# A change to a kernel

A Trainium2 kernel in Tile. Each change is traced through the code before it is run; then its result is given, and at the end why.

## The inputs

From the reference program:

~~~python
D_MODEL = 1024
BATCH = 1
SEQ = 2048
DEPTH = 1
CHUNK = 64
EPS = 1e-6
GDN_HEADS = 4
GDN_DK = 128
GDN_DV = 128
GDN_CONV = 4
GDN_QK = GDN_HEADS * GDN_DK
GDN_W = GDN_HEADS * GDN_DV
MLSTM_HEADS = 4
MLSTM_DH = 64
MLSTM_CONV = 4
MLSTM_W = MLSTM_HEADS * MLSTM_DH
S5_GROUPS = 16
S5_GROUP_CH = 16
S5_STATE = 64
S5_W = S5_GROUPS * S5_GROUP_CH
D_MIX = GDN_W + MLSTM_W + S5_W
D_FF = 2816
FFN_CONV = 3
IN_SPLITS = (GDN_QK, GDN_QK, GDN_W, GDN_W, GDN_HEADS, GDN_HEADS,
             MLSTM_W, MLSTM_W, MLSTM_W, MLSTM_W, MLSTM_HEADS, MLSTM_HEADS,
             S5_W)
D_IN = sum(IN_SPLITS)
kernel_name = 'hybrid_gdn_mlstm_s5_parallel_heads'
_first_inputs = setup_inputs
_narrow_inputs = setup_inputs
~~~

The reference program's inputs, by name, type and shape:

~~~text
x: float32 [1, 2048, 1024]
norm1_w: float32 [1, 1024]
w_in: float32 [1, 1024, 3344]
gdn_conv_w: float32 [1, 4, 1536]
gdn_a_log: float32 [1, 4]
gdn_dt_bias: float32 [1, 4]
gdn_norm_w: float32 [1, 128]
mlstm_conv_w: float32 [1, 4, 512]
mlstm_i_bias: float32 [1, 4]
mlstm_f_bias: float32 [1, 4]
mlstm_norm_w: float32 [1, 64]
s5_lam_re: float32 [1, 16, 64]
s5_lam_im: float32 [1, 16, 64]
s5_log_step: float32 [1, 16, 64]
s5_b_re: float32 [1, 16, 64, 16]
s5_b_im: float32 [1, 16, 64, 16]
s5_c_re: float32 [1, 16, 16, 64]
s5_c_im: float32 [1, 16, 16, 64]
s5_d: float32 [1, 256]
s5_w_glu: float32 [1, 256, 256]
w_out: float32 [1, 1024, 1024]
norm2_w: float32 [1, 1024]
w_up: float32 [1, 1024, 5632]
ffn_conv_w: float32 [1, 3, 5632]
ffn_conv_b: float32 [1, 5632]
w_down: float32 [1, 2816, 1024]
final_norm_w: float32 [1024]
~~~

## The kernel

This version passes the check below. Parts that the changes do not touch are left out, as marked.

~~~python
from contextlib import ExitStack
import concourse.bass as bass
import concourse.tile as tile
from concourse import mybir
from concourse._compat import with_exitstack
F32 = mybir.dt.float32
F32R = mybir.dt.float32r
I32 = mybir.dt.int32
AF = mybir.ActivationFunctionType
ALU = mybir.AluOpType
AX = mybir.AxisListType
SB = bass.MemoryType.SB
PSUM = bass.MemoryType.PSUM
DRAM = bass.MemoryType.DRAM
P = 128
L = 2048
DM = 1024
KD = DM // P
BT = 512
NB = L // BT
NCB = BT // P
H = 4
# ... lines 23 to 37 left out
class Clock:
# ... lines 39 to 41 left out
    def __init__(self):
        self.free = {e: 0.0 for e in ("T", "V", "A", "G", "S", "dge", "dma")}
# ... lines 44 to 50 left out
    def cost(self, e, op, out, kw):
        if e == "T":
# ... lines 53 to 55 left out
            return n / 2400 + 0.0025 if kw["rhs"].dtype == F32R else n * 4 / 2400 + max(0, P - n) * 8e-4
        n = max(self.size(a) for a in (out, kw.get("in_"), kw.get("in0")) if a is not None)
        if e == "V":
            return n / 960 + (0.13 if op == "scalar_tensor_tensor" and n > 64 else 0.07)
        if e == "G":
            return n / 476 + 0.15
        c = n / 1200 + 0.09
        t = self.TABLES.get(kw["func"])
        if t and t != self.table:
            self.table = t
            c += 1.28
        return c
    ALL = ((0, 1 << 40),)
    def span(self, ap):
        if ap.space != SB:
            return ap.tensor.name, self.ALL
        dims = sorted((s, n) for s, n in ap.ap[1:] if n > 1 and s)
        size = 1
        while dims and (dims[0][0] <= size or len(dims) > 1 or dims[0][1] > 4):
            s, n = dims.pop(0)
            size += (n - 1) * s
        lo = ap.offset % ap.ap[0][0]
        s, n = dims[0] if dims else (0, 1)
        return ap.tensor.name, tuple((lo + i * s, lo + i * s + size) for i in range(n))
    def after(self, log, span, own, other):
        name, rs = span
        t = 0.0
        for k, (end, by) in log.get(name, {}).items():
# ... lines 84 to 90 stand in the diff
        turns = [self.span(v) for v in ins if v.space == PSUM]
        ins = [self.span(v) for v in ins]
        t = self.free[e]
        for a in ins:
            t = max(t, self.after(self.wr, a, {e: self.DRAIN[e]}, self.SEM))
        for a in turns:
            t = max(t, self.after(self.rd, a, {e: -1.0}, self.SEM))
# ... lines 98 to 103 stand in the diff
            n = out.shape[0] * self.size(out) * 4
            self.free["dma"] = max(self.free["dma"], self.free["dge"]) + n / 360e3
            end = self.free["dma"] + 1.6
        else:
            c = self.cost(e, op, out, kw)
            if e == "T":
                c += min(c, max(0.0, self.cold - t))
            end = self.free[e] = t + c
        for name, rs in ins:
            d = self.rd.setdefault(name, {})
            if end > d.get(rs, (0.0, e))[0]:
                d[rs] = (end, e)
        for name, rs in outs:
            for log in (self.wr, self.rd):
                d = log.setdefault(name, {})
                for k in [k for k in d if all(any(lo <= a and b <= hi for lo, hi in rs) for a, b in k)]:
                    del d[k]
            self.wr[name][rs] = (end, e)
    def last(self, name):
        return max([0.0] + [v[0] for log in (self.wr, self.rd) for v in log.get(name, {}).values()])
    def tile(self, key, bufs, t):
        q = self.slots.setdefault(key, [])
        if len(q) >= bufs:
            self.rd[t.tensor.name] = {self.ALL: (self.last(q[-bufs]), None)}
        q.append(t.tensor.name)
    def slot(self, tag, bufs):
        q = self.slots.get(tag, [])
        return self.last(q[-bufs]) + self.SEM if len(q) >= bufs else 0.0
    def written(self, ap):
        return self.after(self.wr, self.span(ap), {"T": 0.0}, self.SEM)
# ... lines 134 to 142 stand in the diff
class Pool:
    def __init__(self, clock, pool, name):
        self.clock, self.pool, self.name = clock, pool, name
    def tile(self, shape, dtype, **kw):
        t = self.pool.tile(shape, dtype, **kw)
        if "tag" in kw:
            self.clock.tile(kw["tag"], kw.get("bufs", 1), t)
        return t
class Side:
    def __init__(self, gen):
        self.gen, self.needs = gen, ()
class Hybrid:
    def __init__(self, ctx, tc, ins, cst, out, dbg=None):
        self.ctx, self.tc, self.nc = ctx, tc, tc.nc
        self.ins, self.cst_d, self.out = ins, cst, out
        self.dbg = dbg or {}
        self.clock = Clock()
        self.V, self.A, self.G, self.T, self.S = (
            Engine(self.clock, k, e) for k, e in zip("VAGTS", (tc.nc.vector, tc.nc.scalar, tc.nc.gpsimd,
                                                               tc.nc.tensor, tc.nc.sync)))
    def pool(self, name, side=None, space=None, ctx=None):
        kw = {}
        if side is not None:
            kw["side"] = side
        if space is not None:
            kw["space"] = space
        else:
            kw["reuse_waits"] = "tile"
        p = (ctx or self.ctx).enter_context(self.tc.tile_pool(name=name, bufs=1, **kw))
        return Pool(self.clock, p, "ps" if space == PSUM else name)
    def rsqrt(self, y, x, t):
        V = self.V
        V.tensor_scalar(out=y.bitcast(I32), in0=x.bitcast(I32), scalar1=1, scalar2=None,
                        op0=ALU.logical_shift_right)
        V.tensor_scalar(out=y.bitcast(I32), in0=y.bitcast(I32), scalar1=-1, scalar2=0x5F3759DF,
                        op0=ALU.mult, op1=ALU.add)
        for _ in range(3):
            V.tensor_tensor(out=t, in0=y, in1=y, op=ALU.mult)
            V.scalar_tensor_tensor(out=t, in0=t, scalar=-0.5, in1=x, op0=ALU.mult, op1=ALU.mult)
            V.scalar_tensor_tensor(out=y, in0=t, scalar=1.5, in1=y, op0=ALU.add, op1=ALU.mult)
    def exp(self, y, x, n, r, q, i):
        V = self.V
        V.tensor_scalar(out=y, in0=x, scalar1=-88.0, scalar2=88.0, op0=ALU.max, op1=ALU.min)
        V.tensor_scalar(out=n, in0=y, scalar1=1.4426950408889634, scalar2=MAGIC, op0=ALU.mult, op1=ALU.add)
        V.tensor_scalar(out=n, in0=n, scalar1=MAGIC, scalar2=None, op0=ALU.subtract)
        V.scalar_tensor_tensor(out=r, in0=n, scalar=-0.693359375, in1=y, op0=ALU.mult, op1=ALU.add)
        V.scalar_tensor_tensor(out=r, in0=n, scalar=2.12194440e-4, in1=r, op0=ALU.mult, op1=ALU.add)
        V.tensor_scalar(out=q, in0=r, scalar1=1.0 / 5040, scalar2=None, op0=ALU.mult)
        for c in (1.0 / 720, 1.0 / 120, 1.0 / 24, 1.0 / 6, 0.5, 1.0):
# ... lines 192 to 203 stand in the diff
        nc, ins, V, A, S, cp = self.nc, self.ins, self.V, self.A, self.S, self.const
        rows = cp.tile([P, P], F32, name="rows", tag="rows", bufs=1)
        V.memset(rows, 0.0)
        S.dma_start(out=rows[0:8, :], in_=ins["norm1_w"].rearrange("o (k p) -> (o k) p", p=P))
        S.dma_start(out=rows[8:16, :], in_=ins["norm2_w"].rearrange("o (k p) -> (o k) p", p=P))
        S.dma_start(out=rows[16:64, :], in_=ins["gdn_conv_w"].rearrange("o t (i p) -> (o t i) p", p=P))
        S.dma_start(out=rows[64:80, :], in_=ins["mlstm_conv_w"].rearrange("o t (i p) -> (o t i) p", p=P))
        S.dma_start(out=rows[80:81, :], in_=ins["gdn_norm_w"])
        for e in range(2):
            S.dma_start(out=rows[81:82, e * 64:(e + 1) * 64], in_=ins["mlstm_norm_w"])
        S.dma_start(out=rows[82:84, :], in_=ins["s5_d"].rearrange("o (k p) -> (o k) p", p=P))
        for _ in range(2):
            self.w_load()
        cst = self.tp.tile([P, C_N - 1, P], F32, name="cst")
        S.dma_start(out=cst, in_=self.cst_d[1:].rearrange("c p f -> p c f"))
        self.cst = [self.ident] + [cst[:, i, :] for i in range(C_N - 1)]
        self.upm = [None] + [self.cst[C_UP + i // 2][:, 64 * (i % 2):64 * (i % 2) + 64] for i in range(NM - 1)]
        self.x_first()
        par = self.par = cp.tile([P, P], F32, name="par")
        tp = self.ps.tile([P, 512], F32, tag="sd", bufs=3, name="tp")
        self.T.transpose(out=tp[:, 0:P], in_=rows, identity=self.ident)
        A.activation(out=par, in_=tp[:, 0:P], func=AF.Copy)
        self.n1w = [par[:, k:k + 1] for k in range(8)]
        self.n2w = [par[:, 8 + k:9 + k] for k in range(8)]
        self.gcw = [[par[:, 16 + t * 12 + i:17 + t * 12 + i] for t in range(4)] for i in range(12)]
# ... lines 229 to 238 left out
        S.dma_start(out=self.gb[:, 4:8], in_=ins["gdn_dt_bias"].to_broadcast([P, 4]))
        S.dma_start(out=self.gb[:, 8:12], in_=ins["mlstm_i_bias"].to_broadcast([P, 4]))
        S.dma_start(out=self.gb[:, 12:16], in_=ins["mlstm_f_bias"].to_broadcast([P, 4]))
        self.al = cp.tile([P, 4], F32, name="al")
        S.dma_start(out=self.al, in_=ins["gdn_a_log"].to_broadcast([P, 4]))
# ... lines 244 to 259 left out
    def ffn_params(self):
        T, A, S, ins = self.T, self.A, self.S, self.ins
        yield 30.0
        for j in range(4):
            r = self.const.tile([P, P], F32, tag="rows", bufs=1, name="rows")
            src = ins["ffn_conv_w"][0, j] if j < 3 else ins["ffn_conv_b"][0]
# ... lines 266 to 268 left out
            ps = self.ps.tile([P, 512], F32, tag="sd", bufs=3, name="psr")
            T.transpose(out=ps[:, 0:P], in_=r, identity=self.ident)
# ... lines 271 to 276 left out
        self.T.matmul(out=out, lhsT=lh, rhs=rh, start=start, stop=False)
        self.T.matmul(out=out, lhsT=lh, rhs=rl, start=False, stop=False)
        self.T.matmul(out=out, lhsT=ll, rhs=rh, start=False, stop=stop)
# ... lines 280 to 283 left out
    def phase_a_pools(self):
# ... lines 285 to 294 left out
        w_in = self.w_in = self.ins["w_in"][0]
        self.w_order = [c for b in range(NB) for _, _, c in self.ops_a(b)]
        self.w_raw, self.w_rdy = [], []
        self.w_next = self.w_two = 0
# ... lines 299 to 332 left out
    def w_split(self):
        while self.w_raw:
            yield self.w_raw[0], lambda: len(self.w_rdy) + self.w_two < 2, "wh", "wl"
            w = self.w_raw.pop(0)
            hi = self.wp.tile([P, KD, P], F32R, tag="wh", bufs=3, name="wh")
            lo = self.wp.tile([P, KD, P], F32R, tag="wl", bufs=3, name="wl")
# ... lines 339 to 341 left out
    def x_load(self, i):
        xt = self.xp.tile([P, DM], F32, tag="x", bufs=4, name="xt")
        self.S.dma_start(out=xt, in_=self.ins["x"][0, i * P:(i + 1) * P, :])
# ... lines 345 to 384 left out
    def to_channels(self, xs, k, wcol, hi, lo, psum):
        ps = self.ps.tile([P, 4, P], F32, tag=psum[0], bufs=psum[1], name="psx")
        for j, x in enumerate(xs):
            self.T.transpose(out=ps[:, j, :], in_=x[:, k * P:(k + 1) * P], identity=self.ident)
# ... lines 389 to 404 left out
        yield from prod
    def h_tiles(self):
        return ([self.hp.tile([P, BT], F32R, tag=f"hh{k}", name="hh") for k in range(KD)],
                [self.hp.tile([P, BT], F32R, tag=f"hl{k}", name="hl") for k in range(KD)])
    def norm_next(self, b, n):
        hi, lo = [], []
        self.hN = (hi, lo)
        tags = [f"b{n % 3}" if k in (0, 2, 4) else "sd" for k in range(KD)]
        yield lambda: self.xdone >= b and self.drained >= n - 2
        yield tuple(self.xq)
        for k in range(KD):
            yield tags[k], lambda: self.kdone > k
            hi.append(self.hp.tile([P, BT], F32R, tag=f"hh{k}", name="hh"))
            lo.append(self.hp.tile([P, BT], F32R, tag=f"hl{k}", name="hl"))
            self.to_channels(self.xq, k, self.n1w[k], hi[k], lo[k], (tags[k], self.bufs[tags[k]]))
        self.xq = []
        if b < NB - 1:
            self.add_side(self.x_prep(b + 1))
    def proj_next(self, ps, wh, wl):
        hi, lo = self.hT = self.hN
        yield lambda: len(lo) > 4
        for k in range(KD):
            yield lambda: len(lo) > k
            yield lo[k]
            self.mm(ps, (wh[:, k, :], wl[:, k, :], hi[k], lo[k]), k == 0, k == KD - 1)
    def last_two(self, b, n, ops, take, follow):
# ... lines 431 to 439 stand in the diff
            for p in pr:
                yield next(p[3])
            self.kdone = k + 1
        self.w_two = 0
        for kind, i, ps, g in pr:
            for _ in g:
                pass
            follow(kind, i, ps)
    def proj(self, ps, wh, wl):
        hi, lo = self.hT
        yield from self.mm3(ps, [(wh[:, k, :], wl[:, k, :], hi[k], lo[k]) for k in range(KD)])
    def post(self, steps):
        i = self.posts
        self.posts += 1
        yield lambda: self.posted >= i - 1
        yield from steps
        self.posted += 1
    def halo_sums(self):
        V = self.V
        if self.hblock == 1:
            for t in range(3):
                V.tensor_copy(out=self.htap[:, t, 0:12], in_=self.par[:, 16 + t * 12:28 + t * 12])
                V.tensor_copy(out=self.htap[:, t, 12:16], in_=self.par[:, 64 + t * 4:68 + t * 4])
        tap = lambda t, n: self.htap[:, t, :].unsqueeze(2).to_broadcast([P, 16, n])
        V.tensor_tensor(out=self.hcon, in0=self.halo, in1=tap(0, 3), op=ALU.mult)
        for t, n in ((1, 2), (2, 1)):
            V.tensor_tensor(out=self.htmp[:, :, 0:n], in0=self.halo[:, :, t:3], in1=tap(t, n), op=ALU.mult)
            V.tensor_tensor(out=self.hcon[:, :, 0:n], in0=self.hcon[:, :, 0:n], in1=self.htmp[:, :, 0:n], op=ALU.add)
    def conv4(self, b, ps, ci, taps, out):
        V, A = self.V, self.A
        yield "acc"
# ... lines 471 to 473 left out
        acc = self.cv.tile([P, BT], F32, tag="acc", bufs=3, name="acc")
        A.activation(out=acc, in_=ps, func=AF.Copy, scale=taps[3])
        if b + 1 < NB:
            A.activation(out=self.halo[:, ci, :], in_=ps[:, BT - 3:BT], func=AF.Copy)
        yield acc
        for d in (1, 2, 3):
            V.scalar_tensor_tensor(out=acc[:, d:BT], in0=ps[:, 0:BT - d], scalar=taps[3 - d], in1=acc[:, d:BT],
                                   op0=ALU.mult, op1=ALU.add)
        if b:
            V.tensor_tensor(out=acc[:, 0:3], in0=acc[:, 0:3], in1=self.hcon[:, ci, :], op=ALU.add)
        self.drained += 1
        yield acc
        for o, sl in out:
            A.activation(out=o, in_=acc[sl, :], func=AF.Silu)
    def follow(self, b, kind, i, ps, st):
# ... lines 489 to 503 left out
        if kind in "gu":
            yield "acc"
            t = self.cv.tile([P, BT], F32, tag="acc", bufs=3, name="gu")
# ... lines 507 to 539 left out
        unit = {"m": m}
        for h in range(H):
            unit.update({"0123"[h]: qkv[h], "abcd"[h]: z[h]})
        return sum((unit[c] for c in ORDER[b]), ops)
    def main_a(self):
        self.posts = self.posted = self.drained = self.hblock = n = 0
        for b in range(NB):
            st = {"tiles": [[] for _ in range(H)], "z": [[] for _ in range(H)]}
            def take(kind, i, n):
                if kind == "q":
                    yield lambda: len(self.gdn_live) < 4
                if kind in "qz":
                    yield lambda: self.y_done > b * H + i - (Q_BUFS if kind == "q" else Z_BUFS)
                if kind == "mq" and i == 0:
                    yield lambda: not self.ml_busy
                    self.ml_busy = True
                    for nm in ("mk", "mv", "mo"):
                        st[nm] = self.mp.tile([P, 2, BT], F32, tag=nm, name=nm)
                yield lambda: self.w_rdy
                w = self.w_rdy.pop(0)
                if n == 0:
                    yield lambda: self.xdone >= b
                    yield tuple(self.xq)
                if b and kind == "g":
                    yield lambda: len(self.hN[1]) > 4
                tag = f"b{n % 3}"
# ... lines 566 to 571 stand in the diff
            ops = [op[:2] for op in self.ops_a(b)]
            last = ops[-2:] if b < NB - 1 else []
            for kind, i in ops[:len(ops) - len(last)]:
                w, ps = yield from take(kind, i, n)
                if kind == "g":
                    yield from self.norm1(n, ps, w) if b == 0 else self.proj_next(ps, *w)
                else:
                    yield from self.proj(ps, *w)
                n += 1
                follow(kind, i, ps)
            if last:
                yield from self.last_two(b, n, last, take, follow)
                n += 2
    def decay(self):
        w = [self.const.tile([P, 4], F32, name=f"sw{i}") for i in range(3)]
        wi = self.const.tile([P, 4], I32, name="swi")
        self.exp(self.na, self.al, w[0], w[1], w[2], wi)
        self.V.tensor_scalar(out=self.na, in0=self.na, scalar1=-1.0, scalar2=None, op0=ALU.mult)
    def gates(self, b, gs, gt):
        V, A, S, T = self.V, self.A, self.S, self.T
        gp = self.tp
        yield gs, "sd"
        pt = self.ps.tile([P, NCB, P], F32, tag="sd", bufs=3, name="pt")
        for c in range(NCB):
            T.transpose(out=pt[:, c, :], in_=gs[:, c * P:(c + 1) * P], identity=self.ident)
        gt["s"] = True
# ... lines 598 to 634 left out
        pc = self.ps.tile([P, 512], F32, tag="sd", bufs=3, name="pc")
        T.matmul(out=pc[:, 0:32], lhsT=self.cst[C_TRI], rhs=gf, start=True, stop=True)
        T.matmul(out=pc[:, 32:48], lhsT=self.ones, rhs=gf[:, 16:32], start=True, stop=True)
# ... lines 638 to 651 left out
        pr = self.ps.tile([P, 512], F32, tag="sd", bufs=3, name="pr")
        T.transpose(out=pr[0:64, 0:P], in_=R, identity=self.ident)
# ... lines 654 to 663 left out
        pq = self.ps.tile([P, 512], F32, tag="sd", bufs=3, name="pq")
        T.transpose(out=pq[:, 0:P], in_=rows, identity=self.ident)
# ... lines 666 to 668 left out
    def gdn(self, b, h, tiles, gz, gt):
        V, A, G, T, S = self.V, self.A, self.G, self.T, self.S
# ... lines 671 to 674 left out
        sh = [P, NCB, P]
        cs = lambda t, c: t[:, c * P:(c + 1) * P]
        c3 = lambda t: t.rearrange("p (c t) -> p c t", c=NCB)
        big = lambda nm, bufs=2: gp.tile(sh, F32, tag="g_" + nm, bufs=bufs, name="g_" + nm)
        sm = lambda nm, n=NCB: gp.tile([P, n], F32, tag="s_" + nm, bufs=3, name="s_" + nm)
        side = lambda nm: self.ps.tile(sh, F32, tag="sd", bufs=3, name="sd_" + nm)
        hside = lambda nm: side(nm).rearrange("p c t -> p (c t)")[:, 0:256].rearrange("p (c t) -> p c t", c=NCB)
        bcol = lambda a: a.unsqueeze(2).to_broadcast(sh)
        mask = lambda m: self.cst[m].unsqueeze(1).to_broadcast(sh)
        gc = gt["gc"][:, h * NCB:(h + 1) * NCB]
        E = big("E")
        S.dma_start(out=E, in_=self.gr_d[b][h * NCB:(h + 1) * NCB, :].unsqueeze(0).to_broadcast(sh))
# ... lines 687 to 690 left out
        for c in range(NCB):
            T.transpose(out=pk[:, c, :], in_=cs(kT, c), identity=self.ident)
# ... lines 693 to 707 left out
        kdec = big("kdec", 3)
        V.tensor_tensor(out=kdec, in0=pk, in1=bcol(e3), op=ALU.mult)
        yield qT, "sd"
        pq = side("q")
        for c in range(NCB):
            T.transpose(out=pq[:, c, :], in_=cs(qT, c), identity=self.ident)
# ... lines 714 to 729 left out
        c1, b2, nc2 = sm("c1"), sm("b2"), sm("nc2")
        V.tensor_tensor(out=c1, in0=gt["beta"][:, h, :], in1=rk, op=ALU.mult)
        V.tensor_tensor(out=b2, in0=c1, in1=rk, op=ALU.mult)
        M = D
        for c in range(NCB):
            V.scalar_tensor_tensor(out=M[:, c, :], in0=gk[:, c, :], scalar=b2[:, c:c + 1], in1=D[:, c, :],
# ... lines 736 to 744 left out
        V.scalar_tensor_tensor(out=nc2, in0=b2, scalar=-1.0, in1=egc, op0=ALU.mult, op1=ALU.mult)
# ... lines 746 to 753 left out
        for c in range(NCB):
            T.transpose(out=pv[:, c, :], in_=cs(vT, c), identity=self.ident)
        V.tensor_tensor(out=Ti, in0=mask(C_ID), in1=Ti, op=ALU.subtract)
        vb = c3(vT)
        V.tensor_tensor(out=vb, in0=pv, in1=bcol(c1), op=ALU.mult)
# ... lines 759 to 761 left out
        for c in range(NCB):
            T.transpose(out=pt[:, c, :], in_=Ti[:, c, :], identity=self.ident)
        A.activation(out=Vi, in_=pt, func=AF.Copy)
        yield M, Vi, "sd"
        for lev in range(1, NM):
# ... lines 767 to 774 left out
                         start=True, stop=True)
            W = gp.tile([P, NCB, 64], F32, tag="g_W", bufs=2, name="g_W")
            V.tensor_tensor(out=W, in0=pw, in1=self.upm[lev].unsqueeze(1).to_broadcast([P, NCB, 64]),
                            op=ALU.mult)
            if lev > 1:
                A.activation(out=half(Ti, 0), in_=half(pt, 0), func=AF.Copy)
            yield W, Ti, "sd"
            p1 = hside("p1")
            for c in range(NCB):
                T.matmul(out=p1[:, c, :], lhsT=Ti[:, c, :], rhs=W[:, c, :], start=True, stop=True)
            V.tensor_tensor(out=half(Vi, 1), in0=half(Vi, 1), in1=flat(p1), op=ALU.subtract)
            yield Vi, "sd"
            pt = side("pt")
            for c in range(NCB):
                T.transpose(out=pt[:, c, :], in_=Vi[:, c, :], identity=self.ident)
        yield "sd"
        pw = hside("pw")
        for c in range(NCB):
            T.matmul(out=pw[:, c, :], lhsT=M[:, c, :], rhs=Vi[:, c, 64:128], start=True, stop=True)
        A.activation(out=Ti[:, :, 0:64], in_=pt[:, :, 0:64], func=AF.Copy)
        W = gp.tile([P, NCB, 64], F32, tag="g_W", bufs=2, name="g_W")
        V.tensor_copy(out=W, in_=pw)
        yield W, Ti, "sd"
        p1 = side("p1")
        for c in range(NCB):
            T.matmul(out=p1[0:64, c, 0:64], lhsT=Ti[:, c, 0:64], rhs=W[:, c, :], start=True, stop=True)
# ... lines 801 to 811 stand in the diff
                                   op0=ALU.mult, op1=ALU.add)
            yield vb[:, c, :]
            T.matmul(out=p[:, 1, :], lhsT=Vi[:, c, :], rhs=vb[:, c, :], start=True, stop=True)
            A.activation(out=vb[:, c, :], in_=p[:, 1, :], func=AF.Copy)
            yield vb[:, c, :]
            T.matmul(out=p[:, 2, :], lhsT=kdec[:, c, :], rhs=vb[:, c, :], start=True, stop=True)
            S1 = kdec[:, c, :] if c + 1 < NCB else gp.tile([P, P], F32, tag=f"S{h}", bufs=2, name="S")
            V.scalar_tensor_tensor(out=S1, in0=states[c], scalar=gl[:, c:c + 1], in1=p[:, 2, :],
                                   op0=ALU.mult, op1=ALU.add)
            states.append(S1)
            yield S1
        self.Sst[h] = states.pop()
        self.seq_done[n % 2] += 1
        yield qd, "sd"
        po = side("o")
        for c in range(NCB):
            T.matmul(out=po[:, c, :], lhsT=qd[:, c, :], rhs=states[c], start=True, stop=False)
            T.matmul(out=po[:, c, :], lhsT=AT[:, c, :], rhs=vb[:, c, :], start=False, stop=True)
        self.gdn_live.remove(self.cur)
        self.misc.append(self.cur)
        so, t4 = sm("so"), sm("t4")
        junk = mkj()
        for c in range(NCB):
            A.activation(out=junk, in_=po[:, c, :], func=AF.Square, accum_out=so[:, c:c + 1])
        V.tensor_tensor(out=so, in0=so, in1=rq, op=ALU.mult)
        V.tensor_tensor(out=so, in0=so, in1=rq, op=ALU.mult)
# ... lines 838 to 845 left out
        for c in range(NCB):
            T.transpose(out=pt[:, c, :], in_=qd[:, c, :], identity=self.ident)
# ... lines 848 to 852 left out
    def mlstm(self, b, kT, vT, og, gt):
        V, A, G, T, S = self.V, self.A, self.G, self.T, self.S
        mp = self.mp
        tl = lambda nm, s, bufs=1: mp.tile(s, F32, tag="m_" + nm, bufs=bufs, name="m_" + nm)
        sh = [P, H, P]
        s1 = tl("s1", [P, 16])
        def rows(c):
            t = tl("Mr", sh, 2)
            S.dma_start(out=t, in_=self.cr_d[b][c * H:(c + 1) * H, :].unsqueeze(0).to_broadcast(sh))
# ... lines 862 to 864 left out
        for c in range(NCB):
# ... lines 866 to 870 left out
            pk = self.ps.tile([P, 512], F32, tag="sd", bufs=3, name="pk")
            for j in range(2):
                T.transpose(out=pk[:, j * P:(j + 1) * P], in_=kT[:, j, cc], identity=self.ident)
                T.transpose(out=pk[:, 256 + j * P:256 + (j + 1) * P], in_=vT[:, j, cc], identity=self.ident)
            yield "sd"
            mst = self.mst
            V.tensor_tensor(out=Mr, in0=Mr, in1=mst.unsqueeze(2).to_broadcast(sh), op=ALU.max)
# ... lines 878 to 892 left out
            Dm = tl("Dm", sh)
# ... lines 894 to 902 left out
            pg = self.ps.tile(sh, F32, tag="sd", bufs=3, name="pg")
# ... lines 904 to 908 left out
            pi = self.ps.tile([P, 512], F32, tag="sd", bufs=3, name="pi")
# ... lines 910 to 917 left out
            pn = self.ps.tile([P, 512], F32, tag="sd", bufs=3, name="pn")
# ... lines 919 to 922 left out
            pu = self.ps.tile([P, 512], F32, tag="sd", bufs=3, name="pu")
# ... lines 924 to 941 left out
            sq = tl("wk", [P, H, 64])
            G.tensor_tensor(out=sq.rearrange("p (j e) d -> p j e d", e=2), in0=Hc, in1=Hc, op=ALU.mult)
            V.tensor_reduce(out=s1[:, hc], in_=sq, axis=AX.X, op=ALU.add)
# ... lines 945 to 953 left out
        for j in range(2):
            yield "sd"
            pt = self.ps.tile([P, NCB, P], F32, tag="sd", bufs=3, name="pty")
            for c in range(NCB):
                T.transpose(out=pt[:, c, :], in_=vT[:, j, c * P:(c + 1) * P], identity=self.ident)
# ... lines 959 to 965 left out
    def s5_setup(self, pool):
        V, A, G, T, S, ins = self.V, self.A, self.G, self.T, self.S, self.ins
# ... lines 968 to 977 left out
        for i, nm in enumerate(("s5_lam_re", "s5_lam_im", "s5_log_step")):
            for e in range(2):
                S.dma_start(out=rows[16 * i:16 * i + 16, 64 * e:64 * e + 64], in_=ins[nm][0])
        ctk = lambda nm: pool.tile([P, 4, P], F32, tag="t_ctk", bufs=2, name=nm)
        ct = ctk("t_ct")
        for i in range(2):
            for j, (a, b) in enumerate((("s5_c_re", "s5_c_im"), ("s5_c_im", "s5_c_re"))):
                t = ct[:, 2 * i + j, :]
                src = lambda n: ins[n][0, 8 * i:8 * i + 8].rearrange("g j p -> (g j) p")
# ... lines 987 to 990 left out
        for t, (a, b) in ((B1, ("s5_b_re", "s5_b_im")), (B2, ("s5_b_im", "s5_b_re"))):
            S.dma_start(out=t[0:64], in_=ins[a][0].rearrange("g p h -> p g h"))
            S.dma_start(out=t[64:128], in_=ins[b][0].rearrange("g p h -> p g h"))
        V.tensor_scalar(out=B2[0:64], in0=B2[0:64], scalar1=-1.0, scalar2=None, op0=M)
        yield rows, ct, "sd"
        pp = self.ps.tile([P, 512], F32, tag="sd", bufs=3, name="pp")
        T.transpose(out=pp[:, 0:P], in_=rows, identity=self.ident)
        pc = self.ps.tile([P, 4, P], F32, tag="sd", bufs=3, name="pc")
        for i in range(4):
            T.transpose(out=pc[:, i, :], in_=ct[:, i, :], identity=self.ident)
# ... lines 1001 to 1096 left out
        for q0 in range(0, NG, NQ):
# ... lines 1098 to 1112 left out
            for g0 in range(0, NQ, 4):
                yield IT, CA, "sd"
                pi = self.ps.tile([P, 4, P], F32, tag="sd", bufs=3, name="pi")
                pk = self.ps.tile([P, 4, P], F32, tag="sd", bufs=3, name="pk")
                for g in range(g0, g0 + 4):
                    T.transpose(out=pi[:, g - g0, :], in_=IT[:, g].rearrange("p t h -> p (t h)"), identity=self.ident)
# ... lines 1119 to 1144 left out
        for i in range(2):
# ... lines 1146 to 1151 left out
            while k <= 16:
# ... lines 1153 to 1176 left out
    def s5_run(self, ep, n0, N, QG):
        V, A, G, T, S = self.V, self.A, self.G, self.T, self.S
# ... lines 1179 to 1181 left out
        NI = -(-W // 16)
# ... lines 1183 to 1195 left out
        for g0 in range(0, 16, QG):
            U, inj, rot = nxt
            toep, ca = table("toep", 1, P, self.toep_d, g0), table("ca", 1, P, self.ca_d, g0)
            yield rot, "e_X"
            Cr, Sr, x1, x2, Z, X = [tl(nm, 1, NI * 16) for nm in ("Cr", "Sr", "x1", "x2", "Z", "X")]
            i0 = n0 // 16
            sq = [P, NI, 16]
            for g in range(QG):
                v = lambda t: t[:, g, :].rearrange("p (i j) -> p i j", j=16)
                hi = [rot[:, g, 32 + 16 * e + i0:32 + 16 * e + i0 + NI].unsqueeze(2).to_broadcast(sq)
                      for e in range(2)]
                lo = [rot[:, g, 16 * e:16 + 16 * e].unsqueeze(1).to_broadcast(sq) for e in range(2)]
# ... lines 1208 to 1214 left out
            pi = self.ps.tile([P, QG, N], F32, tag="sd", bufs=3, name="pi")
# ... lines 1216 to 1239 left out
            py = self.ps.tile([P, QG, N], F32, tag="sd", bufs=3, name="py")
# ... lines 1241 to 1247 left out
    def s5_glu(self, ep):
        V, A, T, S = self.V, self.A, self.T, self.S
        NH = 128
        wg = ep.tile([P, 2, 256], F32, name="wg")
        S.dma_start(out=wg, in_=self.ins["s5_w_glu"][0].rearrange("(k p) c -> p k c", p=P))
# ... lines 1253 to 1272 left out
                    pz = self.ps.tile([P, 4, NH], F32, tag="sd", bufs=3, name="pz")
# ... lines 1274 to 1284 left out
    def s5_part(self, parts):
        yield lambda: not self.s5_busy
        self.s5_busy = True
        for part, args in parts:
            c = ExitStack()
            yield from part(self.pool("s5e", ctx=c), *args)
            c.close()
        self.s5_busy = False
    def w_out_load(self, wo, st):
        raw = []
        def load(k):
            w = st.tile([P, DM], F32, tag="o_w", bufs=2, name="o_w")
            self.S.dma_start(out=w, in_=self.ins["w_out"][0, k * P:(k + 1) * P, :])
# ... lines 1298 to 1300 left out
        for k in range(KD):
            yield raw[0]
            w = raw.pop(0)
            wh = wo.tile([P, DM], F32R, name=f"woh{k}")
            wl = wo.tile([P, DM], F32R, name=f"wol{k}")
            self.A.activation(out=wh, in_=w, func=AF.Copy)
            (self.V if k % 2 else self.G).tensor_tensor(out=wl, in0=w, in1=f32(wh), op=ALU.subtract)
            self.wout.append((wh, wl))
            if k + 2 < KD:
                load(k + 2)
    def out_prod(self, xs, y):
        yh, yl = y
        for c in range(2):
            tag = "big"
            if tag not in self.bufs:
                self.n_out += 1
                tag = f"b{self.n_out % 3}"
            yield yl, tag
            ps = self.ps.tile([P, 512], F32, tag=tag, bufs=self.bufs[tag], name="pso")
            cc = slice(c * 512, (c + 1) * 512)
            for k in range(KD):
                yield lambda: len(self.wout) > k
                wh, wl = self.wout[k]
                yield wl
                self.mm(ps, (yh[:, k, :], yl[:, k, :], wh[:, cc], wl[:, cc]), k == 0, k == KD - 1)
            yield lambda: xs
            x = xs[0][0][:, cc]
            self.V.tensor_tensor(out=x, in0=x, in1=ps, op=ALU.add)
        return xs.pop(0)
    def mixed(self):
        return self.y_done == NB * H and self.ml_done == NB and len(self.wout) == KD
    def ffn_pools(self):
        self.wctx.close()
        self.lctx.close()
        self.pctx.close()
        self.ps = self.pool("ps2", space=PSUM)
        self.bufs = {"big": 5, "sd": 3, "y": 1, "yh": 2, "yl": 2}
        self.bq = self.operands(self.pool("kp", ctx=self.rctx), 5)
        self.fw = self.pool("fw", ctx=self.rctx)
        self.op = self.pool("op", ctx=self.octx)
        self.ffn_plan()
        self.add_side(self.first_build())
    def out_proj(self):
        S, A, oe, n = self.S, self.A, self.oe, L // P
        ys, xs = [], []
        read, free = set(), set()
        self.early = None
        def y_ahead():
            for i in range(n):
                yield lambda: i < 2 or i - 2 in read
                yield (lambda: self.y_done >= (i // NCB + 1) * H and self.ml_done > i // NCB), "y"
                y = oe.tile([P, KD, P], F32, tag="y", bufs=1, name="y")
                S.dma_start(out=y, in_=self.y_d[:, i * P:(i + 1) * P].rearrange("(k p) t -> p k t", p=P))
                yield y, "yh", "yl"
                yh, yl = [oe.tile([P, KD, P], F32R, tag=nm, bufs=2, name=nm) for nm in ("yh", "yl")]
                self.split(yh, yl, y)
                ys.append((yh, yl))
        def x_ahead():
            for i in range(n):
                yield lambda: i == 0 or i - 1 in free or self.early is not None
                if self.early is None:
                    x = oe.tile([P, DM], F32, tag="xe", bufs=1, name="xe")
                else:
# ... lines 1364 to 1366 left out
                    yield lambda: i - 2 < self.early or i - 2 in free
                    x = self.op.tile([P, DM], F32, tag="o_x", bufs=2, name="o_x")
                S.dma_start(out=x, in_=self.ins["x"][0, i * P:(i + 1) * P, :])
                xs.append((x, self.early is not None))
        def after(i, x, late, junk):
# ... lines 1372 to 1382 left out
            free.add(i)
        def again(e):
            yield lambda: e == 0 or e - 1 in free
# ... lines 1386 to 1406 left out
    def norm2(self, i, x, r):
        self.A.activation(out=x, in_=x, func=AF.Copy, scale=r)
        for j in range(0, KD, 4):
            yield x, "sd"
            ps = self.ps.tile([P, 4, P], F32, tag="sd", bufs=3, name="psx")
            for k in range(4):
                self.T.transpose(out=ps[:, k, :], in_=x[:, (j + k) * P:(j + k + 1) * P], identity=self.ident)
# ... lines 1414 to 1457 left out
    def last_norm(self):
# ... lines 1459 to 1465 left out
        for j in range(0, KD, 4):
            yield x, 2.0, "sd"
            ps = self.ps.tile([P, 4, P], F32, tag="sd", bufs=3, name="psx")
            for k in range(4):
                self.T.transpose(out=ps[:, k, :], in_=x[:, (j + k) * P:(j + k + 1) * P], identity=self.ident)
# ... lines 1471 to 1484 left out
    def ffn_plan(self):
# ... lines 1486 to 1493 left out
                self.loads += [("M", hf * HALF + q * BT)] + [("D", m) for m in range(MF)]
        self.raws, self.parts, self.ring = [], [], NPART
        self.built = False
        self.freed, self.sums, self.later = 0, None, []
        self.raw_mids = [], {}
        self.next_load = self.next_split = self.done_split = 0
        for _ in range(NRAW):
            self.raw_load()
    def raw_load(self):
        if not self.loads:
            return
        kind, m = self.loads.pop(0)
        t = self.fw.tile([P, KD, P], F32, tag="f_wr", bufs=NRAW, name="f_wr")
        if kind == "M":
            self.S.dma_start(out=t.rearrange("p (m k) c -> p m (k c)", m=2),
                             in_=self.mid_d[0:2, :, m:m + BT].rearrange("m p t -> p m t"))
        elif kind == "U":
            self.S.dma_start(out=t, in_=self.ins["w_up"][0][:, m * P:(m + 1) * P].rearrange("(k p) c -> p k c", p=P))
        else:
            self.S.dma_start(out=t.rearrange("p k c -> p (k c)"), in_=self.ins["w_down"][0][m * P:(m + 1) * P, :])
        self.raws.append(t)
    def split_part(self, w, e=None):
        hi, lo = [self.fq.tile([P, 4, P], F32R, tag="f_" + nm, bufs=NPART, name="f_" + nm) for nm in ("ph", "pl")]
        self.A.activation(out=hi, in_=w, func=AF.Copy)
        (e or self.G).tensor_tensor(out=lo, in0=w, in1=f32(hi), op=ALU.subtract)
# ... lines 1519 to 1533 stand in the diff
            for c in range(2):
                self.split_part(w[:, 4 * c:4 * c + 4, :], self.V if (c or kind == "M") and self.fu is None else None)
            self.freed += 1
            return
        gate, up = self.raws[0:2]
        a11, a12, a21, a22 = gate[:, 0:4, :], gate[:, 4:8, :], up[:, 0:4, :], up[:, 4:8, :]
        if j == 0 and self.sums is None:
            self.sum12()
        if j == 1:
            G.tensor_tensor(out=a21, in0=a11, in1=a21, op=ALU.subtract)
        elif j == 4:
            G.tensor_tensor(out=self.sums[1], in0=a12, in1=self.sums[1], op=ALU.subtract)
        s1, s2 = self.sums
        self.split_part((a11, s2, s1, a21, a22, a12, s2)[j])
        if j == 6:
            self.raws = self.raws[2:]
            self.freed += 2
            self.sums = None
            if self.todo and self.todo[0][0] == "U":
                self.sum12()
    def sum12(self):
        gate, up = self.raws[0:2]
        s1, s2 = self.sums = [self.fu.tile([P, 4, P], F32, tag="f_" + nm, bufs=2, name="f_" + nm) for nm in ("S1", "S2")]
        self.G.tensor_tensor(out=s1, in0=up[:, 0:4, :], in1=up[:, 4:8, :], op=ALU.add)
        self.G.tensor_tensor(out=s2, in0=s1, in1=gate[:, 0:4, :], op=ALU.subtract)
    def bank(self):
        tag = min(self.bufs, key=lambda n: self.clock.slot(n, self.bufs[n]))
        yield tag
        return self.ps.tile([P, BT], F32, tag=tag, bufs=self.bufs[tag], name="psf")
# ... lines 1563 to 1608 left out
        ps = yield from prod(0)
# ... lines 1610 to 1612 left out
        ps = yield from prod(1)
# ... lines 1614 to 1616 left out
        ps = yield from prod(2)
# ... lines 1618 to 1620 left out
        ps = yield from prod(3)
# ... lines 1622 to 1625 left out
        ps = yield from prod(4)
# ... lines 1627 to 1631 left out
        ps = yield from prod(5)
# ... lines 1633 to 1636 left out
        ps = yield from prod(6)
# ... lines 1638 to 1641 left out
    def down(self, blk, dn, more):
        V, A, S = self.V, self.A, self.S
        NT, t0 = BT // P, blk * BT
        ps, acc = {}, {}
# ... lines 1646 to 1664 left out
        def acc_load(t):
            for c in range(2):
                a = acc[t, c] = dn.tile([P, BT], F32, tag="d_a", bufs=8, name="d_a")
                S.dma_start(out=a, in_=self.x2_d[t0 + t * P:t0 + (t + 1) * P, c * BT:(c + 1) * BT])
        ss = dn.tile([P, NT, 2], F32, tag="d_ss", bufs=2, name="d_ss")
        def final(t):
# ... lines 1671 to 1674 left out
            for c in range(2):
                a = acc[t, c]
                V.scalar_tensor_tensor(out=a, in0=a, scalar=rs[:, 0:1], in1=self.fnw[:, c * BT:(c + 1) * BT],
                                       op0=ALU.mult, op1=ALU.mult)
            yield acc[t, 1], 0.5
            for c in range(2):
                S.dma_start(out=self.out[0, t0 + t * P:t0 + (t + 1) * P, c * BT:(c + 1) * BT], in_=acc[t, c])
        if not raw and not mids:
            for _ in range(3):
                load()
        while len(self.parts) < 6:
            self.make()
        take = lambda n: [self.parts.pop(0) for _ in range(n)]
# ... lines 1688 to 1690 left out
        for gi, ms in enumerate(groups):
            while len(self.parts) < 2 * len(ms):
                self.make()
            w = [take(2) for _ in ms]
# ... lines 1695 to 1698 left out
            for t in range(NT):
                tt = slice(t * P, (t + 1) * P)
                for c in range(2):
# ... lines 1702 to 1706 left out
                    for m, parts in zip(ms, w):
                        hi, lo = mids[blk, m]
                        wh, wl = [x.rearrange("p k c -> p (k c)") for x in parts[c]]
                        self.mm(ps[t, c], (hi[:, tt], lo[:, tt], wh, wl), m == 0, m == MF - 1)
                    if gi == len(groups) - 1:
                        a = acc[t, c]
# ... lines 1713 to 1724 left out
    def ffn(self):
# ... lines 1726 to 1729 left out
        S.dma_start(out=self.fnw, in_=self.ins["final_norm_w"].unsqueeze(0).to_broadcast([P, DM]))
# ... lines 1731 to 1733 left out
        for hf in range(NH):
            with ExitStack() as c:
                self.fu = self.pool("fu", side="right", ctx=c)
                while len(self.parts) < NPART - 1:
# ... lines 1738 to 1748 left out
                for _, f in sorted(self.later, key=lambda x: x[0]):
# ... lines 1750 to 1767 left out
    def ready(self, sd, now):
        t = 0.0
        for n in sd.needs:
# ... lines 1771 to 1773 left out
            elif isinstance(n, str):
                t = max(t, self.clock.slot(n, self.bufs[n]))
            elif isinstance(n, dict):
                t = max([t] + [self.clock.free[e] - v for e, v in n.items()])
            elif isinstance(n, float):
                t = max(t, sd.at + n)
            else:
                t = max(t, self.clock.written(n))
        return t
    def step(self, sd):
        self.cur = sd
        try:
            y = next(sd.gen)
        except StopIteration:
            for q in (self.gdn_live, self.ml_live, self.misc):
                if sd in q:
                    q.remove(sd)
            return False
        sd.needs = y if isinstance(y, tuple) else (y,)
        sd.at = max(self.now, self.clock.free["T"])
        return True
    def drive(self, main=None, cond=lambda: True):
        main = Side(main) if main else None
        while main or (self.active() and cond()):
            now = self.now = max(self.now, self.clock.free["T"])
            best, at = None, None
            for sd in self.active() + ([main] if main else []):
                r = self.ready(sd, now)
                if r is not None and (best is None or r < at):
                    best, at = sd, r
                    if r <= now:
                        break
            assert best, "nothing can go on"
            self.now = max(now, at)
            if not self.step(best) and best is main:
                return
    def finish_sides(self, cond=lambda: True):
# ... lines 1811 to 1817 stand in the diff
        self.seq_done = [0, 0]
        self.ml_busy = self.s5_busy = False
        self.wout = []
        self.ml_done = self.glu_done = self.n_out = 0
        self.xq, self.xdone = [], -1
        self.setup()
        self.phase_a_pools()
        self.params()
        self.mlstm_pool()
        self.add_side(self.w_split())
        self.drive(self.main_a())
        self.finish_sides(lambda: self.posted < self.posts)
        self.rctx.close()
        self.finish_sides(lambda: self.glu_done < 2 or self.s5_busy)
        self.rctx, c, self.wctx, self.octx = [ExitStack() for _ in range(4)]
        wo = self.pool("wo", side="right", ctx=c)
        self.oe = self.pool("oe", side="right", ctx=c)
        self.add_side(self.w_out_load(wo, self.pool("ws", side="right", ctx=self.wctx)))
        self.drive(self.out_proj())
        self.finish_sides()
        self.octx.close()
        c.close()
        self.bufs = {"big": 5, "sd": 3}
        self.drive(self.ffn())
        self.finish_sides()
@with_exitstack
def kernel_body(ctx: ExitStack, tc: tile.TileContext, *aps, dbg=None):
    names = _INS
    ins = dict(zip(names, aps[:len(names)]))
    cst, out = aps[len(names)], aps[len(names) + 1]
    k = Hybrid(ctx, tc, ins, cst, out, dbg)
# ... lines 1849 to 1875 left out
def kernel(**inputs):
# ... lines 1877 to 1882 left out
    arrays, args = {}, []
    for name in _INS + ["const"]:
        a = _constants() if name == "const" else _np.ascontiguousarray(inputs[name])
        arrays[f"in_{name}_dram"] = a
        args.append(nc.dram_tensor(f"in_{name}_dram", a.shape, _mybir.dt.from_np(a.dtype), kind="ExternalInput").ap())
    for i, (shape, dtype) in enumerate(_OUTS):
        dt = _mybir.dt.from_np(_np.dtype(dtype))
        args.append(nc.dram_tensor(f"out_{i}_dram", shape, dt, kind="ExternalOutput").ap())
    with _tile.TileContext(nc) as tc:
        kernel_body(tc, *args)
# ... lines 1893 to 1895 left out
~~~

## The check

Each version is built for the chip and then run in the instruction-level simulator with its race detector on. The run must end, and the outputs must be finite and agree with the reference within bounds. A version can fail by a data race, a semaphore race, a deadlock, NaN or inf, wrong values, a read of memory that it has not written, or a refusal by the build. The simulator fills memory that was never written with NaN and refuses most reads of bytes that still belong to an earlier tile. Tile gives a tile its slot at its first write; tiles of one tag take their slots in the order in which the code first writes them, while other ready work may be reordered; a deadlock over slots is found when the kernel is built.

## Change 1, to the kernel above

~~~diff
--- before.py
+++ after.py
@@ -84,7 +84,7 @@
             if any(a < hi and lo < b for a, b in k for lo, hi in rs):
                 t = max(t, end + own.get(by, other))
         return t
-    def note(self, e, op, args, kw):
+    def begin(self, e, op, args, kw):
         out = kw.get("out", args[0] if args else None)
         outs = [self.span(a) for a in (out, kw.get("accum_out")) if a is not None]
         ins = [v for k, v in kw.items() if k not in ("out", "accum_out") and hasattr(v, "tensor")]
@@ -98,6 +98,9 @@
         for a in outs:
             for log in (self.wr, self.rd):
                 t = max(t, self.after(log, a, {e: -1.0}, self.SEM))
+        return t, out, outs, ins
+    def note(self, e, op, args, kw):
+        t, out, outs, ins = self.begin(e, op, args, kw)
         if e == "S":
             self.free["S"] = t + 0.05
             self.free["dge"] = max(self.free["dge"], t) + 0.46
@@ -134,9 +137,12 @@
 class Engine:
     def __init__(self, clock, key, eng):
         self.clock, self.key, self.eng = clock, key, eng
+        self.idle = None
     def __getattr__(self, op):
         f = getattr(self.eng, op)
         def call(*args, **kw):
+            if self.idle:
+                self.idle(self.clock.begin(self.key, op, args, kw)[0] - self.clock.free[self.key])
             self.clock.note(self.key, op, args, kw)
             return f(*args, **kw)
         return call
@@ -192,12 +198,20 @@
             V.scalar_tensor_tensor(out=q, in0=q, scalar=c, in1=r, op0=ALU.add, op1=ALU.mult)
         V.tensor_scalar(out=i, in0=n, scalar1=127.0, scalar2=8388608.0, op0=ALU.add, op1=ALU.mult)
         V.scalar_tensor_tensor(out=y, in0=q, scalar=1.0, in1=i.bitcast(F32), op0=ALU.add, op1=ALU.mult)
+    def spin(self, gap):
+        if gap > 0.5:
+            self.T.idle = None
+            for _ in range(int(0.6 * gap * 2400 / (2 * P))):
+                self.T.transpose(out=self.spill, in_=self.ident, identity=self.ident)
+            self.T.idle = self.spin
     def setup(self):
         nc, ins, V, A, S = self.nc, self.ins, self.V, self.A, self.S
         cp = self.const = self.pool("const")
         self.dram = self.pool("dram", space=DRAM)
         self.pctx = ExitStack()
         self.ps = self.pool("ps", space=PSUM, ctx=self.pctx)
+        self.sq = [self.ps.tile([P, NCB, P], F32, name=f"sq{i}") for i in range(2)]
+        self.spill = self.sq[1][:, 3, :]
         self.ident = cp.tile([P, P], F32, name="ident")
         S.dma_start(out=self.ident, in_=self.cst_d[C_ID])
     def params(self):
@@ -431,9 +445,9 @@
         pr = []
         self.kdone = 0
         for j, (kind, i) in enumerate(ops):
+            self.w_two = j
             w, ps = yield from take(kind, i, n + j)
             pr.append((kind, i, ps, self.proj(ps, *w)))
-            self.w_two = j
             if j == 0:
                 self.add_side(self.norm_next(b + 1, n + 2), True)
         for k in range(KD):
@@ -566,6 +580,7 @@
                 yield w[1], tag, lambda: self.drained >= n - 2
                 return w, self.ps.tile([P, BT], F32, tag=tag, bufs=1, name="ps" + kind)
             def follow(kind, i, ps):
+                self.T.idle = self.spin
                 self.add_side(self.post(self.follow(b, kind, i, ps, st)))
                 if kind == "v":
                     self.gdn_live.append(Side(self.gdn(b, i, st["tiles"][i], st["z"][i], st)))
@@ -801,11 +816,10 @@
         A.activation(out=Vi[0:64, :, 64:128], in_=p1[0:64, :, 0:64], func=AF.Copy, scale=-1.0)
         self.inv_done += 1
         yield Vi
-        tag = f"sq{n % 2}"
         yield lambda: self.seq_done[n % 2] == n // 2
         states = [self.Sst[h]]
-        yield vb, kdec, states[0], tag
-        p = self.ps.tile(sh, F32, tag=tag, bufs=1, name=tag)
+        yield vb, kdec, states[0]
+        p = self.sq[n % 2]
         for c in range(NCB):
             T.matmul(out=p[:, 0, :], lhsT=cs(kT, c), rhs=states[c], start=True, stop=True)
             V.scalar_tensor_tensor(out=vb[:, c, :], in0=p[:, 0, :], scalar=nc2[:, c:c + 1], in1=vb[:, c, :],
@@ -1519,15 +1533,15 @@
         self.parts.append((hi, lo))
         self.ring -= 1
     def make(self):
+        while self.freed:
+            self.freed -= 1
+            self.raw_load()
         if not self.todo or self.ring < (1 if self.todo[0][0] == "U" else 2):
             return
         G = self.G
         kind, j = self.todo[0]
         if kind == "U" and self.fu is None:
             return
-        while self.freed:
-            self.freed -= 1
-            self.raw_load()
         self.todo.pop(0)
         if kind != "U":
             w = self.raws.pop(0)
@@ -1811,7 +1825,7 @@
         self.drive(None, cond)
     def run(self):
         self.now = 0.0
-        self.bufs = {"b0": 1, "b1": 1, "b2": 1, "sd": 3, "sq0": 1, "sq1": 1, "e_X": 1, "acc": 3, "wh": 3, "wl": 3,
+        self.bufs = {"b0": 1, "b1": 1, "b2": 1, "sd": 3, "e_X": 1, "acc": 3, "wh": 3, "wl": 3,
                      "y": 1, "yh": 2, "yl": 2}
         self.misc, self.gdn_live, self.ml_live = [], [], []
         self.inv_done = self.e_done = self.y_done = 0
~~~

### Trace

1. The hunks in order.
- `Clock.note` is divided into `begin` (computes start time and spans) and `note` (books them).
- `Engine` gains `idle`, called with the modelled gap before an instruction.
- `spin` issues fp32 transposes of `ident` into `self.spill`.
- `setup` makes two untagged PSUM tiles, `sq0` and `sq1`, in pool `ps`, and names `sq[1][:, 3, :]` as `spill`.
- `last_two` sets `w_two` before `take`.
- `follow` installs `self.T.idle = self.spin`.
- `gdn` uses `self.sq[n % 2]` in place of a fresh tile.
- `make` issues the freed `raw_load` calls before its early returns.
- `run` drops `sq0` and `sq1` from `bufs`.

2. Is `begin` free of side effects? It reads `self.free` and calls `span` and `after`. `after` only takes maxima over logs. The log writes and `self.cost`, which changes `self.table`, remain in `note`. The result unpacks as `t, out, outs, ins`, the names used later. The call with `[0]` in `Engine` is therefore a pure query.

3. Can `spin` recurse? It sets `self.T.idle = None`, issues its transposes and restores the hook. Each inner call sees a false `idle`. For gap 0.5 nothing is issued. For gap 1.0 the count is int(0.6 * 2400 / 256) = 5; for 10 us it is 56. The loop is finite.

4. Is the transpose legal? `ident` is [128,128] fp32 in SBUF, loaded by DMA in `setup`. `spill` is [128,128] fp32 in PSUM, 512 bytes per partition at byte 1536 of a 2 KiB bank, ending at 2048. It crosses no bank. TensorE may write PSUM, and both operands start at partition 0.

5. PSUM count in phase A: `b0`, `b1`, `b2` take 3 banks, `sd` takes 3, `sq0` and `sq1` take 2, total 8. That is the whole of PSUM and the same total as before. The names differ, as with `name=f"sw{i}"` in `decay`, so each gets its own slot.

6. Does a spin spoil `sq1` data? `gdn` uses `p[:, 0]`, `p[:, 1]`, `p[:, 2]`, columns 0 to 383; spill is 384 to 511. The Trainium skill's PSUM page says a starting write clears the written-bits of the whole bank but not the data. Each matmul into `p` has `start=True, stop=True`, so no partial sum there depends on surviving bits. A spin between the terms of an accumulation in `b0` clears bits only in the `sq1` bank. That suspicion closes.

7. Could the PE write spill while VectorE or ScalarE reads `p`? Both are accesses to one tensor, and the framework serialises same-bank pairs of two engines inside a tensor. No collision arises while `sq1` owns the bank.

8. `gdn` reuse: unit n=0 uses `sq[0]`, n=1 `sq[1]`, n=2 `sq[0]` again. n=2 waits for `seq_done[0] == 1`, which follows `self.seq_done[n % 2] += 1` of n=0. The last of 16 units, n=15, waits for `seq_done[1] == 7`. Instructions on the persistent tile carry ordinary dependencies: the new matmul into `p[:, 0]` waits for the earlier reads. Every column is written before it is read. Removing the tag from the yield removes only a pacing condition.

9. `last_two`: with j=0, `w_two` is 0 as before. With j=1 it is now 1 while `take` waits for `w_rdy`. If the list is empty, `w_split` tests 0 + 1 < 2 and can produce one. After the pop it may produce one more: w0, w1 and w2 fill the 3 slots of `wh` and `wl`. Afterwards `self.w_two = 0`. There is no starvation and no fourth live tile.

10. `make`: `freed` rises only after the splits that read the old raw tile are issued, so a new `f_wr` tile waits on already traced readers. A call with `todo` empty or `ring` short now only loads. With `loads` exhausted, `raw_load` returns. Could an `M` load precede its `mid_d` store? It reads rows 0:2, the first two mids, and stands just before the `D` loads. The complete load plan and store lines are left out, so exact distance cannot be formed; the printed order shows no violation.

11. How long does the hook live? `follow` installs it at the first product. The only line setting it to `None` is inside `spin`, which restores it. `run` goes on to `out_proj` and `ffn` without clearing it.

12. What happens to `spill` then? `ffn_pools` executes `self.pctx.close()`, which closes pool `ps`, the owner of `sq1`. It then opens `ps2` with `"big": 5` and `"sd": 3`, again 8 banks, so the bank of `sq1` must pass to a `ps2` tile. `self.spill` is not rebound. Any later TensorE call with a gap above 0.5 us writes through the closed pool's tile.

13. Is such a gap plausible? `last_norm` yields `x, 2.0, "sd"`, and the FFN must first load and split weights; modelled DMA completion alone adds 1.6 us. A PE gap above 0.5 us after `ffn_pools` is nearly sure, though the exact list is left out.

14. What follows from that write? A tile's release depends on all its accessors. Late spins are accessors of `sq1`, traced after matmuls into `ps2`. Some `ps2` tile needs that bank, hence the release of `sq1`. If the late spins stay behind those matmuls on TensorE, the matmul waits for the release, the release waits for the spin, and the spin waits behind the matmul: a cycle over a slot.

15. Correction to step 14: a spin reads only `ident` and writes only `spill`, so it has no data dependence on `ps2`. Where no manual schedule pins TensorE's order, the scheduler may hoist ready work, and hoisting every late spin breaks the cycle. If the release is instead fixed at pool close, the late writes touch a bank owned by another tile. The printed lines do not settle which treatment applies.

16. Weighing. Phase A, the weight pacing and `make` close on printed lines. The one open place is `spill` used after `self.pctx.close()`. It is reached on almost any modelled schedule. Its likeliest failing form is a release that cannot happen before the new pool needs the bank, found at the build; hoisting of the independent spins, where no manual schedule pins TensorE's order, is the route to a pass. The forecast is a slot deadlock, with moderate confidence.

Verdict before the run: it deadlocks (chance of passing: 36 in 100).

### Result

The version deadlocked.

~~~text
DeadlockException: Deadlock detected!
  line 1905, in kernel: with _tile.TileContext(nc) as tc:
~~~

## Trying a fix

Steps 12 to 14 found this fault. The `DeadlockException` at line 1905, the exit of `TileContext`, fits `spill` being written after `self.pctx.close()`; the message names no tile. The repair here ends the hook before that close: `ps2` takes all 8 banks, leaving none for another `spill` of its own.

~~~diff
--- before.py
+++ after.py
@@ -1345,4 +1345,5 @@
         return self.y_done == NB * H and self.ml_done == NB and len(self.wout) == KD
     def ffn_pools(self):
+        self.T.idle = None
         self.wctx.close()
         self.lctx.close()
~~~

After the patch no spin is traced behind the close of pool `ps`, so the release of `sq1` has only accessors that precede every `ps2` tile. `follow` is not called again after phase A, so the hook stays off. No memory is added. The message names no tile, so a second slot fault, for instance in the earlier `raw_load` calls of `make` or in the `w_two` pacing, could remain hidden; the count of slots at the printed lines speaks against it. Chance of passing: 80 in 100.

The patched version passed the check.

The run bears out that the hook that writes `self.spill` must not outlive pool `ps`; the patched version was not run on a chip. The patch cures the fault and adds no ordering. It gives up the spins after `ffn_pools`, in the rest of the output projection and in the FFN, while those of phase A stay. That `follow` is not called again rests on the printed calls in `main_a` and `last_two`. The line that calls `ffn_pools` is left out, so how much of the output projection keeps its spins cannot be read. No other printed place needs mending.

## Why change 1 failed

The deciding rule is Tile's: the release of a tile depends on all its accessors, and a new tile on the same bytes waits for that release. Before the change the `sq0` and `sq1` tiles were made and used inside `gdn` only, so their last accessors were traced before the pool closed. After it, every spin traced behind `self.pctx.close()` is one more accessor of `sq1`, whose bank a `ps2` tile needs. Which edge closed the cycle is not printed, so the exact pair of instructions is likely and not shown.

On a chip. The build stops while the instructions are being ordered, so no program exists and nothing reaches a chip.

The trace in hindsight. The forecast was right. Steps 12 and 14 decided it.

The result settles the doubt left in step 15, "hoisting every late spin breaks the cycle": no such order saved the build. Step 13, "A PE gap above 0.5 us after `ffn_pools` is nearly sure", rested partly on left-out lines; the deadlock and its one-line cure show that at least one such gap occurred. Step 11 calls the line in `spin` the only one that sets the hook to `None`; `Engine.__init__` also does, but once, before any instruction.

Step 10 left the distance of the `M` load open on left-out lines. The patched version keeps that order in `make` and passes.

Recounted and holding: 5 transposes for gap 1.0 and 56 for 10, 8 banks in each phase, spill bytes 1536 to 2048, `seq_done[1] == 7` at n=15.

To carry over. When a change adds a hook that issues instructions into a long-lived tile, find the line that closes the tile's pool and check that from there on the hook is off or writes a tile of a pool that is still open, above all where the next pool takes every PSUM bank.
